# A change to a kernel

A Trainium2 kernel in raw Bass. Each change is traced through the code before it is run; then its result is given, and at the end why.

## The inputs

From the reference program:

~~~python
D_MODEL = 2048
BATCH = 1
SEQ = 256
DEPTH = 1
CHUNK = 64
SB_HEADS = 16
SB_HEAD_DIM = 64
SB_WIDTH = SB_HEADS * SB_HEAD_DIM
SB_QBLOCK = 128
SW_Q_HEADS = 16
SW_KV_HEADS = 2
SW_HEAD_DIM = 64
SW_GROUP = SW_Q_HEADS // SW_KV_HEADS
SW_WIDTH = SW_Q_HEADS * SW_HEAD_DIM
SW_KV_WIDTH = SW_KV_HEADS * SW_HEAD_DIM
SW_WINDOW = 128
SW_WINDOW_CHUNKS = SW_WINDOW // CHUNK
SW_BAND = SW_WINDOW_CHUNKS * CHUNK
MIX_WIDTH = SB_WIDTH + SW_WIDTH
IN_SPLITS = (SB_WIDTH, 2 * SB_WIDTH, 3 * SB_WIDTH, 3 * SB_WIDTH + SW_WIDTH,
             3 * SB_WIDTH + SW_WIDTH + SW_KV_WIDTH)
IN_COLS = 3 * SB_WIDTH + SW_WIDTH + 2 * SW_KV_WIDTH
REL_BUCKETS = 32
REL_MAX_DIST = 128
N_GROUPS = 4
EXPERTS_PER_GROUP = 8
N_EXPERTS = N_GROUPS * EXPERTS_PER_GROUP
TOP_K_IN_GROUP = 2
D_EXPERT = 512
DEEPNORM_ALPHA = (2.0 * DEPTH) ** 0.25
DEEPNORM_BETA = (8.0 * DEPTH) ** -0.25
NORM_EPS = 1e-5
NEG_INF = -1e30
kernel_name = "hymba_stickbreak_swa_sink_hmoe_deepnorm"
def setup_inputs(seed: int = 0) -> dict:
    key = jax.random.key(seed)
    ks = jax.random.split(key, 20)
    f32 = jnp.float32
    nrm = lambda k, shape, s: jax.random.normal(k, shape, f32) * s
    beta = DEEPNORM_BETA
    col_scale = jnp.concatenate([
        jnp.ones((2 * SB_WIDTH,), f32), jnp.full((SB_WIDTH,), beta, f32),
        jnp.ones((SW_WIDTH + SW_KV_WIDTH,), f32), jnp.full((SW_KV_WIDTH,), beta, f32)])
    return {
        "x": nrm(ks[0], (BATCH, SEQ, D_MODEL), 1.0),
        "rel_bias": nrm(ks[1], (REL_BUCKETS, SW_Q_HEADS), 0.3),
        "w_in": nrm(ks[2], (DEPTH, D_MODEL, IN_COLS), D_MODEL ** -0.5) * col_scale,
        "sb_out_gain": 1.0 + nrm(ks[3], (DEPTH, SB_WIDTH), 0.02),
        "sw_out_gain": 1.0 + nrm(ks[4], (DEPTH, SW_WIDTH), 0.02),
        "sw_sinks": nrm(ks[5], (DEPTH, SW_Q_HEADS), 0.5),
        "w_out": nrm(ks[6], (DEPTH, MIX_WIDTH, D_MODEL), MIX_WIDTH ** -0.5 * beta),
        "ln1_g": 1.0 + nrm(ks[7], (DEPTH, D_MODEL), 0.02),
        "ln1_b": nrm(ks[8], (DEPTH, D_MODEL), 0.02),
        "w_router_group": nrm(ks[9], (DEPTH, D_MODEL, N_GROUPS), D_MODEL ** -0.5),
        "b_router_group": nrm(ks[10], (DEPTH, N_GROUPS), 0.01),
        "w_router_expert": nrm(ks[11], (DEPTH, D_MODEL, N_EXPERTS), D_MODEL ** -0.5),
        "b_router_expert": nrm(ks[12], (DEPTH, N_GROUPS, EXPERTS_PER_GROUP), 0.01),
        "w_exp_gate": nrm(ks[13], (DEPTH, N_EXPERTS, D_MODEL, D_EXPERT), D_MODEL ** -0.5),
        "w_exp_up": nrm(ks[14], (DEPTH, N_EXPERTS, D_MODEL, D_EXPERT), D_MODEL ** -0.5 * beta),
        "w_exp_down": nrm(ks[15], (DEPTH, N_EXPERTS, D_EXPERT, D_MODEL), D_EXPERT ** -0.5 * beta),
        "ln2_g": 1.0 + nrm(ks[16], (DEPTH, D_MODEL), 0.02),
        "ln2_b": nrm(ks[17], (DEPTH, D_MODEL), 0.02),
    }
def setup_inputs(seed=0):
    import zlib
    import numpy as np
    out = dict(_drawn_inputs(seed))
    spreads = {}
    factors = {'sb_out_gain': 7.067,
     'sw_out_gain': 6.271,
     'sw_sinks': 8.0,
     'ln1_g': 2.679,
     'b_router_group': 8.0,
     'b_router_expert': 8.0,
     'ln2_g': 2.903,
     'ln2_b': 2.827}
    for name, (base, spread) in spreads.items():
        noise = np.random.default_rng([zlib.crc32(name.encode()), seed]).standard_normal(out[name].shape)
        drawn = base * np.exp(spread * noise) if base else spread * noise
        out[name] = __import__('jax').numpy.asarray(drawn.astype(out[name].dtype))
    for name, factor in factors.items():
        out[name] = (out[name] * factor).astype(out[name].dtype)
    return out
~~~

## The kernel

This version passes the check below. Parts that the changes do not touch are left out, as marked.

~~~python
import math
from contextlib import ExitStack
import numpy as np
import concourse.bass as bass
from concourse import mybir
D = 2048
T = 256
P = 128
KD = D // P
TA = T // P
HEADS = 16
HD = 64
PAIRS = HEADS // 2
KV = 2
BAND = 192
BUCKETS = 32
GROUPS = 4
PER_GROUP = 8
EXPERTS = GROUPS * PER_GROUP
DE = 512
FT = DE // P
SLOTS = 64
ROUNDS = T // SLOTS
ALPHA = 2.0 ** 0.25
EPS = 1e-5
ROUTED = GROUPS + EXPERTS
NEG = -1e30
CHUNK = 2048
RING = 12
AHEAD = 1
ZW = T + P
QB0, KA0, VA0 = 3072, 1024, 2048
KVB0 = 4096
C_ID, C_UI, C_LT, C_ONE, C_CAP, C_IOTA, C_REV, C_MH, C_OH = 0, 128, 256, 384, 512, 640, 896, 904, 908
C_END = C_OH + 320
def shape_constants():
# ... lines 37 to 40 left out
    c[:, C_LT:C_LT + P] = r[:, None] < r[None, :]
    c[:, C_ONE:C_ONE + P] = 1.0
    c[:, C_CAP:C_CAP + P] = np.where(r[:, None] < r[None, :], 0.0, NEG)
    c[:, C_IOTA:C_IOTA + T] = 1 + np.arange(T)[None, :]
# ... lines 45 to 60 left out
def hybrid_block(nc, consts, x, rel_bias, w_in, gains, sinks, w_out, ln1_g, ln1_b, ln1_cols,
                 w_router, b_rg, b_re, w_gate, w_up, w_down, ln2_g, ln2_b, out):
    f32, f32r, bf16, i32 = mybir.dt.float32, mybir.dt.float32r, mybir.dt.bfloat16, mybir.dt.int32
    ALU, ACT, AX = mybir.AluOpType, mybir.ActivationFunctionType, mybir.AxisListType
# ... lines 65 to 72 left out
    with ExitStack() as ctx:
        def sb(name, shape, dt=f32):
            return ctx.enter_context(nc.sbuf_tensor(name, shape, dt))
        def sem(name):
            return ctx.enter_context(nc.semaphore(name))
        def arenas(scope, suffix, dt):
            return [scope.enter_context(nc.sbuf_tensor(name + suffix, shape, dt)) for name, shape in (
                ("ring", [P, RING, CHUNK]), ("xt_arena", [P, KD * T]), ("ot_arena", [P, KD * T]),
                ("hx", [P, TA, D]),
                ("ln_gb", [P, 2, D]))]
        with ExitStack() as rounded:
            ring_r, xt_arena_r, ot_arena_r, hx_r, ln_gb_r = arenas(rounded, "_r", f32r)
        ring, xt_arena, ot_arena, hx, ln_gb = arenas(ctx, "", f32)
        y_arena = sb("y_arena", [P, TA * D])
        cst = sb("cst", [P, C_END])
        attention = sb("attention", [P, 2 * (P + BAND) + 6 * ZW + 5 * T])
        kv_arena = sb("kv_arena", [P, 3 * T])
        sq_arena = sb("sq_arena", [P, 3 * T])
        attention_columns = [0]
        def part(n):
            attention_columns[0] += n
            return attention[:, attention_columns[0] - n:attention_columns[0]]
# ... lines 95 to 104 left out
        sq_acc = sq_arena[:, T:3 * T].rearrange("p (e t) -> p e t", e=2)
        o_raw = sb("o_raw", [P, 2, T])
        small = sb("small", [P, 256])
        oh_bf = sb("oh_bf", [96, 320], bf16)
        max_i = sb("max_i", [P, 1], i32)
        xT = xt_arena[:, :].rearrange("p (k t) -> p k t", t=T)
        x1T = ot_arena[:, :].rearrange("p (k t) -> p k t", t=T)
        y_slots = xt_arena[:, 0:2048]
        oT = ot_arena[:, :].rearrange("p (k t) -> p k t", t=T)
        xg = ot_arena[:, 0:2048].rearrange("p (k s) -> p k s", s=2 * SLOTS)
        hid = xt_arena[:, 2048:2560]
        silu = xt_arena[:, 2560:3072]
        hid_t = xt_arena[:, 3072:3584].rearrange("p (j s) -> p j s", s=2 * SLOTS)
        onehot = ot_arena[:, 2816:3072].rearrange("p (a s) -> p a s", a=TA)
        gated = ot_arena[:, 3072:3328].rearrange("p (a s) -> p a s", a=TA)
        gated_t = ot_arena[:, 3328:3584].rearrange("p (a t) -> p a t", a=TA)
        rankm = ot_arena[:, 3584:3648].rearrange("p (a e) -> p a e", a=TA)
        gates = ot_arena[:, 3648:3712].rearrange("p (a e) -> p a e", a=TA)
        chosen = ot_arena[:, 3712:3776].rearrange("p (a e) -> p a e", a=TA)
        y = y_arena[:, :].rearrange("p (a d) -> p a d", a=TA)
        bias_b = y_arena[:, 0:HEADS * BAND].rearrange("p (h j) -> p h j", h=HEADS)
        probs_b = y_arena[:, HEADS * BAND:HEADS * BAND + 2 * ZW].rearrange("p (e w) -> p e w", e=2)
        w_r = kv_arena[:, 0:KD * ROUTED].rearrange("p (k c) -> p k c", c=ROUTED)
        w_r_b = sq_arena[:, 0:KD * ROUTED].rearrange("p (k c) -> p k c", c=ROUTED)
        logits_t = sq_arena[:, 0:T]
        extra = [xt_arena[:, :].rearrange("p (u n) -> p u n", u=2), y_arena[:, :].rearrange("p (u n) -> p u n", u=2),
                 ln_gb[:, :, :], attention[:, 0:2 * CHUNK].rearrange("p (u n) -> p u n", u=2)]
        wkvb = ot_arena[:, :].rearrange("p (k c) -> p k c", c=T)
        x_hi = hx_r[:, :, :].rearrange("p a (k t) -> p (a k) t", t=T)
        x_lo = ln_gb_r[:, :, :].rearrange("p a (k t) -> p (a k) t", t=T)
        o_hi = xt_arena_r[:, :].rearrange("p (k t) -> p k t", t=T)
        o_lo = ot_arena_r[:, :].rearrange("p (k t) -> p k t", t=T)
        def w_hi(c):
            return ring_r[:, 8 + c % 4, :]
        def w_lo(slot):
            return ring_r[:, slot, :]
        ident, incl = cst[:, C_ID:C_ID + P], cst[:, C_UI:C_UI + P]
        lower, ones = cst[:, C_LT:C_LT + P], cst[:, C_ONE:C_ONE + P]
        cap, iota = cst[:, C_CAP:C_CAP + P], cst[:, C_IOTA:C_IOTA + T]
        rev = cst[:, C_REV:C_REV + PER_GROUP]
        sinks_sb = small[:, 0:16]
        rel3 = small[:, 32:48]
        neg_max = small[:, 48:52].rearrange("p (e a) -> p e a", e=2)
        sums = small[:, 52:56].rearrange("p (e a) -> p e a", e=2)
        sink_e = small[:, 56:60].rearrange("p (e a) -> p e a", e=2)
        row_max = small[:, 60:64].rearrange("p (e a) -> p e a", e=2)
        rms = small[:, 64:68]
        mean_var = small[:, 68:72].rearrange("p (a s) -> p a s", a=TA)
        rstd = small[:, 72:74]
        shift = small[:, 74:76]
        stats = small[:, 80:128].rearrange("p (a c s) -> p a c s", a=TA, c=4)
        router_bias = small[:, 128:164]
        ln1_t = small[:, 164:196]
        rel_r = softp[0:96, 0:16]
        rel_hi = sb("rel_hi", [96, 16], bf16)
        rel_mid = sb("rel_mid", [96, 16], bf16)
        rel_lo = sb("rel_lo", [96, 16], bf16)
        rel_parts = sb("rel_parts", [96, 16], bf16)
        route = o_raw[:, :, :].rearrange("p e t -> p (e t)")
        router_columns = [0]
        def routing(n):
            router_columns[0] += n
            return route[:, router_columns[0] - n:router_columns[0]]
        def by_tile(ap):
            return ap.rearrange("p (a c) -> p a c", a=TA)
        logits, logits_base = by_tile(routing(TA * ROUTED)), by_tile(routing(TA * ROUTED))
        sum_g, sum_b = routing(ROUTED), routing(ROUTED)
        part_g, part_b = routing(ROUTED), routing(ROUTED)
        parts = route[:, 6 * ROUTED:8 * ROUTED]
        g_max, g_off, g_exp, g_sum = routing(TA), routing(TA * GROUPS), routing(TA * GROUPS), routing(TA)
        g_hot = by_tile(routing(TA * GROUPS))
        picked = routing(EXPERTS * TA).rearrange("p (a g e) -> p a g e", a=TA, g=GROUPS)
        e_log = by_tile(routing(TA * PER_GROUP))
        hot = [by_tile(routing(TA * PER_GROUP)) for _ in range(2)]
        e_max = [routing(TA) for _ in range(2)]
        first_of, e_off, e_exp, total = routing(TA), routing(TA), routing(TA), routing(TA)
        gate = [routing(TA) for _ in range(2)]
        either, gate_row, gate_row2 = (by_tile(routing(TA * PER_GROUP)), by_tile(routing(TA * PER_GROUP)),
                                       by_tile(routing(TA * PER_GROUP)))
        max_f = sb("max_f", [P, 1])
        bank = [ctx.enter_context(nc.psum_tensor(f"bank{i}", [P, 512], f32)) for i in range(8)]
        consts_in, small_in, rel_in, kvb_in = sem("consts_in"), sem("small_in"), sem("rel_in"), sem("kvb_in")
        x_in = [sem(f"x_in{q}") for q in range(4)]
        chunk_in = [sem(f"chunk_in{n}") for n in range(8)]
        ln_in, router_in, out_done = sem("ln_in"), sem("router_in"), sem("out_done")
        rel_step, rel_ready, bias_mm, bias_ready = sem("rel_step"), sem("rel_ready"), sem("bias_mm"), sem("bias_ready")
        xt_mm, xt_act, xt_dve = sem("xt_mm"), sem("xt_act"), sem("xt_dve")
        kb_mm, vb_mm, kb_ready, vb_ready = sem("kb_mm"), sem("vb_mm"), sem("kb_ready"), sem("vb_ready")
        pool_setup, x_scaled = sem("pool_setup"), sem("x_scaled")
        x_hi_ready, x_lo_ready = sem("x_hi_ready"), sem("x_lo_ready")
        hi_ready = [sem(f"hi_ready{c}") for c in range(4)]
        lo_ready = [sem(f"lo_ready{c}") for c in range(4)]
        qb_mm, ka_mm, qa_mm, va_mm = sem("qb_mm"), sem("ka_mm"), sem("qa_mm"), sem("va_mm")
        vt_mm, vt_ready = sem("vt_mm"), sem("vt_ready")
        qb_ready, ka_ready, qa_ready, va_ready = sem("qb_ready"), sem("ka_ready"), sem("qa_ready"), sem("va_ready")
        logits_mm, biased, maxed, neg_max_ready = sem("logits_mm"), sem("biased"), sem("maxed"), sem("neg_max_ready")
        exp_b, den_step, probs_ready = sem("exp_b"), sem("den_step"), sem("probs_ready")
        pt_mm, pt_ready, z_mm, abs_ready = sem("pt_mm"), sem("pt_ready"), sem("z_mm"), sem("abs_ready")
        exp_abs, log_ready, sp_raw, sp_ready = sem("exp_abs"), sem("log_ready"), sem("sp_raw"), sem("sp_ready")
        cum_mm, expo_raw, expo_ready, a_ready = sem("cum_mm"), sem("expo_raw"), sem("expo_ready"), sem("a_ready")
        ob_mm, ob_raw, oa_mm, oa_raw = sem("ob_mm"), sem("ob_raw"), sem("oa_mm"), sem("oa_raw")
        sq_b, sq_a, sq_done, ot_ready = sem("sq_b"), sem("sq_a"), sem("sq_done"), sem("ot_ready")
        ss_mm, rms_step, rms_ready = sem("ss_mm"), sem("rms_step"), sem("rms_ready")
        mix_mm, mix_a, mix_b, mix_stats = sem("mix_mm"), sem("mix_a"), sem("mix_b"), sem("mix_stats")
        ln_pow, parts_ready = sem("ln_pow"), sem("parts_ready")
        o_hi_ready, o_lo_ready = sem("o_hi_ready"), sem("o_lo_ready")
        out_hi_ready, out_lo_pool, out_lo_dve = sem("out_hi_ready"), sem("out_lo_pool"), sem("out_lo_dve")
        ln_step, ln_stat, y_init = sem("ln_step"), sem("ln_stat"), sem("y_init")
        normed = [sem(f"normed{n}") for n in range(2)]
        gained_pool, gained_dve = [sem(f"gained_pool{n}") for n in range(2)], [sem(f"gained_dve{n}") for n in range(2)]
        out_pool, out_dve = [sem(f"out_pool{n}") for n in range(2)], [sem(f"out_dve{n}") for n in range(2)]
        x1t_mm, x1t_ready, sums_mm, sums_read = sem("x1t_mm"), sem("x1t_ready"), sem("sums_mm"), sem("sums_read")
        router_mm, router_ready, logits_tr = sem("router_mm"), sem("router_ready"), sem("logits_tr")
        route_step, route_exp, chosen_ready = sem("route_step"), sem("route_exp"), sem("chosen_ready")
        gmax_ready, emax_ready = sem("gmax_ready"), sem("emax_ready")
        rank_mm, count_mm, count_ready = sem("rank_mm"), sem("count_mm"), sem("count_ready")
        duo_in = [sem(f"duo_in{n}") for n in range(RING // 2)]
        extra_in = [sem(f"extra_in{n}") for n in range(4)]
        duo_used = sem("duo_used")
        onehot_ready, gated_ready = sem("onehot_ready"), sem("gated_ready")
        gather_mm, xg_act, xg_dve = sem("gather_mm"), sem("xg_act"), sem("xg_dve")
        gt_mm, gt_ready = sem("gt_mm"), sem("gt_ready")
        silu_ready, hid_ready = sem("silu_ready"), sem("hid_ready")
        hidt_mm, hidt_ready = sem("hidt_mm"), sem("hidt_ready")
        slots_act, slots_dve = sem("slots_act"), sem("slots_dve")
        back_mm, y_added, y_stats = sem("back_mm"), sem("y_added"), sem("y_stats")
        GAIN_POOL, GAIN_DVE = ((0, 3, 4), ()), ((1, 2, 5, 6, 7), (0, 1, 2, 3, 4, 5, 6, 7))
        BIAS_POOL, BIAS_DVE = ((0, 3, 4, 1, 2), (0, 1, 3, 4, 6)), ((5, 6, 7), (2, 5, 7))
        def chunk(buf, n):
            a, c = divmod(n, 4)
            return buf[:, a, 512 * c:512 * c + 512]
        def wait_gained(eng, ln, n):
            if n in GAIN_POOL[ln]:
                eng.wait_ge(gained_pool[ln], GAIN_POOL[ln].index(n) + 1)
            else:
                eng.wait_ge(gained_dve[ln], GAIN_DVE[ln].index(n) + 1)
        def wait_chunk(eng, ln, n):
            if n in BIAS_POOL[ln]:
                eng.wait_ge(out_pool[ln], BIAS_POOL[ln].index(n) + 1)
            else:
                eng.wait_ge(out_dve[ln], BIAS_DVE[ln].index(n) + 1)
        def wait_layernorm(eng, ln):
            eng.wait_ge(out_pool[ln], len(BIAS_POOL[ln]))
            eng.wait_ge(out_dve[ln], len(BIAS_DVE[ln]))
        def ln_gain(eng, ln, buf, n, gains_at, done):
            eng.wait_ge(normed[ln], n + 1)
            eng.tensor_tensor(chunk(buf, n), chunk(buf, n), gains_at(n % 4), ALU.mult).then_inc(done[ln], 1)
        def ln_bias(eng, ln, buf, n, done):
            wait_gained(eng, ln, n)
            c = n % 4
            eng.tensor_tensor(chunk(buf, n), chunk(buf, n), ln_gb[:, 1, 512 * c:512 * c + 512], ALU.add).then_inc(done[ln], 1)
        def loaded_gain(c):
            return ln_gb[:, 0, 512 * c:512 * c + 512]
        DUOS = 12
        HALF_RING = RING // 2
        EARLY_PLACES = [("slot", g) for g in range(6)] + [("extra", n) for n in range(4)] + \
            [("slot", g) for g in range(6)] + [("extra", n) for n in (2, 3)] + [("slot", g) for g in range(6)]
        def early_place(g):
            kind, n = EARLY_PLACES[g]
            fills = EARLY_PLACES[:g + 1].count((kind, n))
            if kind == "extra":
                return extra[n], extra_in[n], 16 * fills
            return ring[:, 2 * n:2 * n + 2, :], duo_in[n], 16 * fills
        def fullest(eng):
            eng.wait_ge(count_ready, 1)
            return eng.value_load(max_i[0:1, 0:1], min_val=0, max_val=T)
        def overflow_rounds(eng, most, round_of_experts):
            with eng.If(most > SLOTS):
                with eng.Fori(1, ROUNDS) as r:
                    round_of_experts(r)
        block = ctx.enter_context(nc.Block())
        @block.sync
        def _(sp):
            sp.dma_start(cst[:, :], consts).then_inc(consts_in, 16)
            for q in range(4):
                sp.dma_start(hx[:, :, 512 * q:512 * q + 512], x_v[:, :, 512 * q:512 * q + 512]).then_inc(x_in[q], 16)
            sp.dma_start(wkvb, w_in_v[:, :, KVB0:KVB0 + 2 * P]).then_inc(kvb_in, 16)
            PROJECTED = (qb_mm, ka_mm, qa_mm, vt_mm)
            def pair_chunks(s, u, reuse):
                for c in ((2, 0, 1, 3) if reuse else range(4)):
                    col = (QB0, KA0, 0, VA0)[c]
                    if reuse:
                        sp.wait_ge(PROJECTED[c], s - 1)
                    slot = 4 * u + c
                    sp.dma_start(ring[:, slot, :].rearrange("p (k c) -> p k c", c=P),
                                 w_in_v[:, :, col:col + P * PAIRS][:, :, ds(P * s, P)]).then_inc(chunk_in[slot], 16)
            pair_chunks(0, 0, False)
            pair_chunks(1, 1, False)
            with sp.Fori(1, PAIRS // 2) as i:
                for u in range(2):
                    pair_chunks(2 * i + u, u, True)
            def ring_duo(slot):
                return ring[:, 2 * slot:2 * slot + 2, :]
            def load_duo(pair, d, to, done):
                if d < 8:
                    src = (w_gate_v if d % 2 == 0 else w_up_v)[ds(pair, 1), :, :, (d // 2) * CHUNK:(d // 2 + 1) * CHUNK]
                    sp.dma_start(to, src.rearrange("o p u n -> p (o u) n")).then_inc(done, 16)
                else:
                    src = w_down_v[ds(pair, 1), :, :, :, DE * (d - 8):DE * (d - 7)]
                    sp.dma_start(to.rearrange("p u (j n) -> p u j n", j=FT),
                                 src.rearrange("o p u j n -> p (o u) j n")).then_inc(done, 16)
            def early_duo(g):
                place, arrived, _ = early_place(g)
                load_duo(g // DUOS, g % DUOS, place, arrived)
            for n in range(16):
# ... lines 310 to 317 left out
                if n == 7:
                    sp.wait_ge(qa_mm, PAIRS)
                    for q in range(4):
                        sp.dma_start(hx[:, :, 512 * q:512 * q + 512],
                                     x_v[:, :, 512 * q:512 * q + 512]).then_inc(x_in[q], 16)
                    sp.dma_start(ln_gb[:, 0, :], ln1_g[0].partition_broadcast(P)).then_inc(ln_in, 16)
# ... lines 324 to 343 left out
            def pairs(first, last, before):
                with sp.Fori(first, last) as i:
                    for d in range(DUOS):
                        sp.wait_ge(duo_used, DUOS * i + before + (d - HALF_RING + 1))
                        load_duo(i, d, ring_duo(d % HALF_RING), duo_in[d % HALF_RING])
            pairs(2, EXPERTS // 2, 0)
            def more(r):
                pairs(0, EXPERTS // 2, r * (DUOS * EXPERTS // 2))
# ... lines 352 to 361 left out
        def _(pool):
# ... lines 363 to 367 left out
            def low_parts(n, u, c):
                pool.wait_ge(hi_ready[c], n + 1)
                pool.tensor_tensor(w_lo(4 * u + c), ring[:, 4 * u + c, :], w_hi(c), ALU.subtract).then_inc(lo_ready[c], 1)
            def square(s, which, raw_ready, done):
                pool.wait_ge(raw_ready, s + 1 + AHEAD)
                pool.wait_ge(sq_done, 2 * s + (1 - which) + AHEAD)
                pool.tensor_tensor(squares[:, :], o_raw[:, which, :], o_raw[:, which, :], ALU.mult).then_inc(done, 1)
                pool.wait_ge(done, s + 1 + AHEAD)
                pool.tensor_tensor(sq_acc[:, which, :], sq_acc[:, which, :], squares[:, :], ALU.add).then_inc(sq_done, 1)
            def pair(s, u, last):
                low_parts(s + 1, 1 - u, 0)
                low_parts(s + 1, 1 - u, 1)
                square(s, 1, ob_raw, sq_b)
                if last:
                    square(s, 0, oa_raw, sq_a)
                low_parts(s + 1, 1 - u, 2)
                low_parts(s + 1, 1 - u, 3)
                if not last:
                    square(s, 0, oa_raw, sq_a)
# ... lines 387 to 393 left out
            def out_low_parts(n):
                pool.wait_ge(out_hi_ready, n - 3)
                pool.tensor_tensor(w_lo(n % 8), ring[:, n % 8, :], w_hi(n), ALU.subtract).then_inc(out_lo_pool, 1)
            pool.wait_ge(rms_step, 1)
            pool.tensor_tensor(rms, rms, cst[:, C_MH:C_MH + 4], ALU.pow).then_inc(rms_ready, 1)
            for n in range(4, 16, 2):
                out_low_parts(n)
            def ln_power(ln):
                pool.wait_ge(ln_step, 3 * ln + 3)
                pool.tensor_tensor(rstd, rstd, cst[:, C_MH:C_MH + 2], ALU.pow).then_inc(ln_pow, 1)
            ln_power(0)
            pool.wait_ge(ln_in, 32)
            for n in GAIN_POOL[0]:
                ln_gain(pool, 0, hx, n, loaded_gain, gained_pool)
                ln_bias(pool, 0, hx, n, out_pool)
            for n in BIAS_POOL[0][len(GAIN_POOL[0]):]:
                ln_bias(pool, 0, hx, n, out_pool)
            pool.wait_ge(duo_used, 8)
            for n in range(TA * 4):
                wait_chunk(pool, 0, n)
                pool.tensor_scalar(chunk(y, n), chunk(hx, n), ALPHA, None, ALU.mult).then_inc(y_init, 1)
            ln_power(1)
            pool.wait_ge(ln_in, 64)
            for n in BIAS_POOL[1]:
                ln_bias(pool, 1, y, n, out_pool)
        @block.scalar
        def _(act):
            def copy(dst, src):
                return act.activation(dst, src, ACT.Copy)
# ... lines 423 to 440 left out
            def high_parts(n, u, c):
                act.wait_ge(chunk_in[4 * u + c], 8 * n + (16 - 8 * u))
                copy(w_hi(c), ring[:, 4 * u + c, :]).then_inc(hi_ready[c], 1)
# ... lines 444 to 456 left out
            def scale_qb(s):
                act.wait_ge(qb_mm, s + 1)
                act.mul(qb_sb[:, :], bank[4][:, 0:T], HD ** -0.5).then_inc(qb_ready, 1)
            def o_high_parts(g):
                copy(o_hi[:, 2 * g:2 * g + 2, :], oT[:, 2 * g:2 * g + 2, :]).then_inc(o_hi_ready, 1)
# ... lines 462 to 489 left out
                    for g in range(2):
                        o_high_parts(g)
                else:
                    high_parts(s + 1, 1 - u, 2)
                act.wait_ge(vt_mm, s + 1)
                copy(vt_sb[:, :], bank[7][:, 0:T]).then_inc(vt_ready, 1)
                act.wait_ge(ob_mm, s + 1)
                act.wait_ge(sq_b, s + AHEAD)
                act.wait_ge(ot_ready, 2 * s + AHEAD)
                copy(o_raw[:, 1, :], bank[1][:, 0:T]).then_inc(ob_raw, 1)
                if last:
                    o_high_parts(2)
                act.wait_ge(va_mm, s + 1)
                copy(va_sb[:, :, :].rearrange("p a c -> p (a c)"), bank[7][:, T:2 * T]).then_inc(va_ready, 1)
                for e in range(2):
                    act.wait_ge(expo_ready, 4 * s + 2 * e + 2)
                    act.activation(zbuf[:, e, :], zbuf[:, e, :], ACT.Exp).then_inc(a_ready, 1)
                if not last:
                    high_parts(s + 1, 1 - u, 3)
                    scale_qb(s + 1)
                act.wait_ge(oa_mm, s + 1)
                act.wait_ge(sq_a, s + AHEAD)
                copy(o_raw[:, 0, :], bank[3][:, 0:T]).then_inc(oa_raw, 1)
            scale_qb(0)
            with act.Fori(0, PAIRS // 2 - 1) as i:
                for u in range(2):
                    pair(2 * i + u, u, False)
            for u in range(2):
                pair(PAIRS - 2 + u, u, u == 1)
            def out_high_parts(n):
                act.wait_ge(mix_mm, n - 3)
                act.wait_ge(chunk_in[n % 8], 16 * (4 + n // 8 + 1))
                copy(w_hi(n), ring[:, n % 8, :]).then_inc(out_hi_ready, 1)
            high_parts(PAIRS, 0, 2)
            act.wait_ge(ot_ready, 2 * PAIRS + AHEAD)
            for g in range(3, 8):
                o_high_parts(g)
            high_parts(PAIRS, 0, 3)
            for q in range(4):
                act.wait_ge(x_in[q], 32)
                act.mul(hx[:, :, 512 * q:512 * q + 512], hx[:, :, 512 * q:512 * q + 512], ALPHA).then_inc(x_scaled, 1)
            for n in range(4, 16):
                out_high_parts(n)
            for g in range(8):
                act.wait_ge(x1t_mm, g + 1)
                copy(x1T[:, 2 * g:2 * g + 2, :].rearrange("p k t -> p (k t)"),
                     bank[4 + g % 4][:, :]).then_inc(x1t_ready, 1)
            def norm(ln, buf, n):
                a = n // 4
                act.activation(chunk(buf, n), chunk(buf, n), ACT.Identity, bias=shift[:, a:a + 1],
                               scale=rstd[:, a:a + 1]).then_inc(normed[ln], 1)
            act.wait_ge(ln_stat, 1)
            for n in range(3):
                norm(0, hx, n)
            act.wait_ge(router_mm, 1)
            for rows in (slice(0, ROUTED), slice(64, 64 + ROUTED)):
                copy(logits_t[rows, :], bank[0][rows, 0:T]).then_inc(router_ready, 1)
            for n in range(3, TA * 4):
                norm(0, hx, n)
            act.wait_ge(gmax_ready, 1)
            act.activation(g_exp, g_off, ACT.Exp).then_inc(route_exp, 1)
            act.wait_ge(emax_ready, 1)
            act.activation(e_exp, e_off, ACT.Exp).then_inc(route_exp, 1)
            def experts(base):
                with act.Fori(0, EXPERTS // 2) as p:
                    i = base + p
                    for b in (0, 2):
                        act.wait_ge(gather_mm, 4 * i + b + 1)
                        copy(xg[:, 4 * b:4 * b + 4, :].rearrange("p k s -> p (k s)"), bank[4 + b][:, :]).then_inc(xg_act, 1)
                    act.wait_ge(gt_mm, i + 1)
                    copy(gated_t[:, :, :].rearrange("p a t -> p (a t)"), bank[1][:, 0:T]).then_inc(gt_ready, 1)
                    act.wait_ge(duo_used, DUOS * i + 8)
                    act.activation(silu, bank[2][:, :], ACT.Silu).then_inc(silu_ready, 1)
                    act.wait_ge(hidt_mm, i + 1)
                    copy(hid_t[:, :, :].rearrange("p j s -> p (j s)"), bank[0][:, :]).then_inc(hidt_ready, 1)
                    for c in (0, 2, 3):
                        act.wait_ge(duo_used, DUOS * i + (9 + c))
                        copy(y_slots[:, 512 * c:512 * c + 512], bank[4 + c][:, :]).then_inc(slots_act, 1)
            most = fullest(act)
            experts(0)
            overflow_rounds(act, most, lambda r: experts(16 * r))
            act.wait_ge(ln_stat, 2)
            for n in range(TA * 4):
                norm(1, y, n)
        @block.vector
        def _(dve):
            steps = [0]
            def link(semaphore, ins):
                steps[0] += 1
                ins.then_inc(semaphore, 1)
                dve.wait_ge(semaphore, steps[0])
            dve.wait_ge(consts_in, 16)
            dve.tensor_copy(oh_bf[:, :], cst[0:96, C_OH:C_OH + 320]).then_inc(rel_ready, 1)
            dve.wait_ge(rel_in, 48)
            link(rel_step, dve.tensor_copy(rel_hi[:, :], rel3[0:96, :]))
            link(rel_step, dve.tensor_tensor(rel_r, rel3[0:96, :], rel_hi[:, :], ALU.subtract))
            link(rel_step, dve.tensor_copy(rel_mid[:, :], rel_r))
            link(rel_step, dve.tensor_tensor(rel_r, rel_r, rel_mid[:, :], ALU.subtract))
            link(rel_step, dve.tensor_copy(rel_lo[:, :], rel_r))
            for part, src in enumerate((rel_hi, rel_mid, rel_lo)):
                rows = slice(part * BUCKETS, (part + 1) * BUCKETS)
                dve.tensor_copy(rel_parts[rows, :], src[rows, :]).then_inc(rel_ready, 1)
            for g in range(1, 8, 2):
                dve.wait_ge(xt_mm, g + 1)
                dve.tensor_copy(xT[:, 2 * g:2 * g + 2, :].rearrange("p k t -> p (k t)"),
                                bank[7][:, :]).then_inc(xt_dve, 1)
            for b in range(6):
                dve.wait_ge(bias_mm, b + 1)
                dve.tensor_copy(bias_b[:, :, 32 * b:32 * b + 32],
                                bank[b][:, :].rearrange("p (j h) -> p h j", h=HEADS)).then_inc(bias_ready, 1)
            dve.wait_ge(bias_ready, 6)
            dve.memset(bias_b[0:64, :, P:BAND], NEG).then_inc(bias_ready, 1)
            dve.memset(bias_b[64:128, :, 0:HD], NEG).then_inc(bias_ready, 1)
            for g in range(8):
                dve.wait_ge(x_hi_ready, g + 1)
                if g == 7:
                    dve.wait_ge(xt_dve, 4)
                dve.tensor_tensor(x_lo[:, 2 * g:2 * g + 2, :], xT[:, 2 * g:2 * g + 2, :], x_hi[:, 2 * g:2 * g + 2, :],
                                  ALU.subtract).then_inc(x_lo_ready, 1)
            dve.wait_ge(bias_ready, 8)
            dve.wait_ge(small_in, 16 * 5)
            for ahead in (expo_raw, ot_ready):
                dve.sem_inc(ahead, AHEAD)
            def o_low_parts(g):
                dve.wait_ge(o_hi_ready, g + 1)
                dve.tensor_tensor(o_lo[:, 2 * g:2 * g + 2, :], oT[:, 2 * g:2 * g + 2, :], o_hi[:, 2 * g:2 * g + 2, :],
                                  ALU.subtract).then_inc(o_lo_ready, 1)
            def pair(s, last):
                for e in range(2):
                    dve.wait_ge(logits_mm, 2 * s + e + 1)
                    dve.tensor_tensor(logits_b[:, e, 0:P], bank[3 + e][:, 0:P],
                                      bias_b[:, ds(2 * s + e, 1), HD:BAND].rearrange("p o j -> p (o j)"),
                                      ALU.add).then_inc(biased, 1)
                    dve.tensor_tensor(logits_b[:, e, P:P + BAND], bank[3 + e][:, P:P + BAND],
                                      bias_b[:, ds(2 * s + e, 1), :].rearrange("p o j -> p (o j)"),
                                      ALU.add).then_inc(biased, 1)
                    dve.wait_ge(biased, 4 * s + 2 * e + 2)
                    dve.reduce_max(row_max[:, e, 0:1], logits_b[:, e, 0:P], AX.X).then_inc(maxed, 1)
                    dve.reduce_max(row_max[:, e, 1:2], logits_b[:, e, P:P + BAND], AX.X).then_inc(maxed, 1)
                    dve.wait_ge(maxed, 4 * s + 2 * e + 2)
                    dve.tensor_scalar(neg_max[:, e, :], row_max[:, e, :], sinks_sb[:, ds(2 * s + e, 1)], -1.0,
                                      ALU.max, ALU.mult).then_inc(neg_max_ready, 1)
                for e in range(2):
# ... lines 633 to 649 left out
                def gain(which, raw_ready):
                    dve.wait_ge(raw_ready, s + 1 + AHEAD)
                    dve.tensor_scalar(oT[:, ds(s + 8 * which, 1), :].rearrange("p o t -> p (o t)"),
                                      o_raw[:, which, :],
                                      small[:, ds(s + 16 + 8 * which, 1)], None, ALU.mult).then_inc(ot_ready, 1)
# ... lines 655 to 676 left out
            def out_low_parts(n):
                dve.wait_ge(out_hi_ready, n - 3)
                dve.tensor_tensor(w_lo(n % 8), ring[:, n % 8, :], w_hi(n), ALU.subtract).then_inc(out_lo_dve, 1)
# ... lines 680 to 683 left out
            def column(ap, n):
                return ap.rearrange("p (k o) -> p k o", o=1).to_broadcast([P, KD, n])
# ... lines 686 to 693 left out
            for dc in range(4):
                dve.wait_ge(x_scaled, dc + 1)
                b0 = 4 * (1 - dc % 2)
                for which, done in ((0, mix_a), (1, mix_b)):
# ... lines 698 to 702 left out
                    for a in range(TA):
                        part = hx[:, a, 512 * dc:512 * dc + 512]
                        dve.scalar_tensor_tensor(part, bank[b0 + 2 * which + a][:, :],
                                                 rms[:, 2 * which + a:2 * which + a + 1], part,
                                                 ALU.mult, ALU.add).then_inc(done, 1)
                dve.wait_ge(mix_b, 2 * dc + 2)
                for a in range(TA):
                    dve.bn_stats(stats[:, a, dc, :], hx[:, a, 512 * dc:512 * dc + 512]).then_inc(mix_stats, 1)
            def layernorm_stats(ln):
                for a in range(TA):
                    dve.bn_aggr(mean_var[:, a, :], stats[:, a, :, :].rearrange("p c s -> p (c s)")).then_inc(ln_step, 1)
                dve.wait_ge(ln_step, 3 * ln + 2)
                dve.tensor_scalar(rstd, mean_var[:, :, 1], EPS, None, ALU.add).then_inc(ln_step, 1)
                dve.wait_ge(ln_pow, ln + 1)
                dve.scalar_tensor_tensor(shift, mean_var[:, :, 0], -1.0, rstd, ALU.mult, ALU.mult).then_inc(ln_stat, 1)
            dve.wait_ge(sums_mm, 1)
            dve.tensor_copy(sum_g, bank[1][:, 0:ROUTED]).then_inc(sums_read, 1)
            dve.tensor_tensor(sum_b, bank[1][:, ROUTED:2 * ROUTED], router_bias, ALU.add).then_inc(sums_read, 1)
            dve.wait_ge(mix_stats, 8)
            layernorm_stats(0)
            dve.wait_ge(sums_read, 2)
            dve.wait_ge(ln_stat, 1)
            dve.wait_ge(ln_in, 32)
            steps[0] = 0
            def step(ins):
                link(route_step, ins)
            def tiles(ap, n):
                return ap.rearrange("p (a o) -> p a o", o=1).to_broadcast([P, TA, n])
            def gain1(n):
                ln_gain(dve, 0, hx, n, loaded_gain, gained_dve)
            for a in range(TA):
                step(dve.scalar_tensor_tensor(logits_base[:, a, :], sum_g, shift[:, a:a + 1], sum_b, ALU.mult, ALU.add))
            gain1(1)
            gain1(2)
            dve.wait_ge(logits_tr, 2)
            for a in range(TA):
                ins = dve.scalar_tensor_tensor(logits[:, a, :], bank[1 + a][:, P:P + ROUTED],
                                               rstd[:, a:a + 1], logits_base[:, a, :], ALU.mult, ALU.add)
                steps[0] += 1
                ins.then_inc(route_step, 1)
            dve.wait_ge(route_step, steps[0])
            g_log = logits[:, :, 0:GROUPS]
            step(dve.reduce_max(g_max, g_log, AX.X))
            dve.tensor_tensor(by_tile(g_off), g_log, tiles(g_max, GROUPS), ALU.subtract).then_inc(gmax_ready, 1)
            step(dve.tensor_tensor(g_hot, g_log, tiles(g_max, GROUPS), ALU.is_equal))
            rev_g = rev[:, 0:GROUPS].rearrange("p (o g) -> p o g", o=1).to_broadcast([P, TA, GROUPS])
            rev_e = rev.rearrange("p (o e) -> p o e", o=1).to_broadcast([P, TA, PER_GROUP])
            step(dve.tensor_tensor(g_hot, g_hot, rev_g, ALU.mult))
            step(dve.reduce_max(first_of, g_hot, AX.X))
            step(dve.tensor_tensor(g_hot, g_hot, tiles(first_of, GROUPS), ALU.is_equal))
            of_group = [P, TA, GROUPS, PER_GROUP]
            hot_group = g_hot.rearrange("p a (g o) -> p a g o", o=1).to_broadcast(of_group)
            step(dve.tensor_tensor(picked, logits[:, :, GROUPS:ROUTED].rearrange("p a (g e) -> p a g e", g=GROUPS),
                                   hot_group, ALU.mult))
            step(dve.reduce_sum(e_log, picked.rearrange("p a g e -> p a e g"), AX.X))
            for k in range(2):
                step(dve.reduce_max(e_max[k], e_log, AX.X))
                step(dve.tensor_tensor(hot[k], e_log, tiles(e_max[k], PER_GROUP), ALU.is_equal))
                step(dve.tensor_tensor(hot[k], hot[k], rev_e, ALU.mult))
                step(dve.reduce_max(first_of, hot[k], AX.X))
                step(dve.tensor_tensor(hot[k], hot[k], tiles(first_of, PER_GROUP), ALU.is_equal))
                if k == 0:
                    step(dve.scalar_tensor_tensor(e_log, hot[k], NEG, e_log, ALU.mult, ALU.add))
            dve.tensor_tensor(e_off, e_max[1], e_max[0], ALU.subtract).then_inc(emax_ready, 1)
            step(dve.tensor_tensor(either, hot[0], hot[1], ALU.add))
            by_group = "p a (g e) -> p a g e"
            dve.tensor_tensor(chosen.rearrange(by_group, g=GROUPS), hot_group,
                              either.rearrange("p a (o e) -> p a o e", o=1).to_broadcast(of_group),
                              ALU.mult).then_inc(chosen_ready, 1)
            gain1(5)
            dve.wait_ge(chosen_ready, 1)
            dve.wait_ge(rank_mm, 1)
            step(dve.scalar_tensor_tensor(rankm, by_tile(bank[3][:, 0:TA * EXPERTS]), 1.0, chosen, ALU.add, ALU.mult))
            def one_hots(p, slots, gated_too):
                for u in range(2):
                    for a in range(TA):
                        rank = ot_arena[:, ds(2 * p + (3584 + 32 * a + u), 1)]
                        gate = ot_arena[:, ds(2 * p + (3648 + 32 * a + u), 1)]
                        to = (gated if gated_too else onehot)[:, a, SLOTS * u:SLOTS * u + SLOTS]
                        if gated_too:
                            dve.tensor_scalar(to, slots, rank, gate, ALU.is_equal, ALU.mult).then_inc(gated_ready, 1)
                        else:
                            dve.tensor_scalar(to, slots, rank, None, ALU.is_equal).then_inc(onehot_ready, 1)
            first_slots = iota[:, 0:SLOTS]
            one_hots(0, first_slots, False)
            ln_bias(dve, 0, hx, 5, out_dve)
            for n in (6, 7):
                gain1(n)
                ln_bias(dve, 0, hx, n, out_dve)
            dve.wait_ge(route_exp, 2)
            step(dve.reduce_sum(g_sum, by_tile(g_exp), AX.X))
            step(dve.scalar_tensor_tensor(total, e_exp, 1.0, g_sum, ALU.add, ALU.mult))
            step(dve.reciprocal(gate[0], total))
            step(dve.tensor_tensor(gate[1], gate[0], e_exp, ALU.mult))
            step(dve.tensor_tensor(gate_row, hot[0], tiles(gate[0], PER_GROUP), ALU.mult))
            step(dve.tensor_tensor(gate_row2, hot[1], tiles(gate[1], PER_GROUP), ALU.mult))
            step(dve.tensor_tensor(gate_row, gate_row, gate_row2, ALU.add))
            step(dve.tensor_tensor(gates.rearrange(by_group, g=GROUPS), hot_group,
                                   gate_row.rearrange("p a (o e) -> p a o e", o=1).to_broadcast(of_group), ALU.mult))
            one_hots(0, first_slots, True)
            dve.wait_ge(count_mm, 1)
            step(dve.reduce_max(max_f[:, :], bank[0][:, 0:EXPERTS], AX.X))
            dve.tensor_copy(max_i[:, :], max_f[:, :]).then_inc(count_ready, 1)
            for ahead in (y_added, y_stats):
                dve.sem_inc(ahead, AHEAD)
            def experts(base, slots):
                with dve.Fori(0, EXPERTS // 2) as p:
                    i = base + p
                    for b in (1, 3):
                        dve.wait_ge(gather_mm, 4 * i + b + 1)
                        dve.tensor_copy(xg[:, 4 * b:4 * b + 4, :].rearrange("p k s -> p (k s)"),
                                        bank[4 + b][:, :]).then_inc(xg_dve, 1)
                    dve.wait_ge(silu_ready, i + 1)
                    dve.tensor_tensor(hid, silu, bank[3][:, :], ALU.mult).then_inc(hid_ready, 1)
                    one_hots(p + 1, slots, False)
                    one_hots(p + 1, slots, True)
                    dve.wait_ge(duo_used, DUOS * i + 10)
                    dve.tensor_copy(y_slots[:, 512:1024], bank[5][:, :]).then_inc(slots_dve, 1)
                    dve.wait_ge(y_init, TA * 4)
                    dve.wait_ge(y_stats, 8 * i + AHEAD)
                    for n in range(9):
                        if n < 8:
                            c, a = divmod(n, TA)
                            part = y[:, a, 512 * c:512 * c + 512]
                            dve.wait_ge(back_mm, 8 * i + n + 1)
                            dve.tensor_tensor(part, part, bank[n % 4][:, :], ALU.add).then_inc(y_added, 1)
                        if n > 0:
                            c, a = divmod(n - 1, TA)
                            dve.wait_ge(y_added, 8 * i + (n + AHEAD))
                            dve.bn_stats(stats[:, a, c, :], y[:, a, 512 * c:512 * c + 512]).then_inc(y_stats, 1)
                dve.wait_ge(y_stats, 8 * base + (8 * (EXPERTS // 2) + AHEAD))
            most = fullest(dve)
            experts(0, first_slots)
            def more(r):
                slots = iota[:, ds(SLOTS * r, SLOTS)]
                one_hots(0, slots, False)
                one_hots(0, slots, True)
                experts(16 * r, slots)
            overflow_rounds(dve, most, more)
            layernorm_stats(1)
            def gain2(n):
                ln_gain(dve, 1, y, n, loaded_gain, gained_dve)
            dve.wait_ge(ln_in, 64)
            for n in range(TA * 4):
                gain2(n)
                if n in BIAS_DVE[1]:
                    ln_bias(dve, 1, y, n, out_dve)
        @block.tensor
        def _(pe):
            mm = pe.matmul
            pe.wait_ge(consts_in, 16)
            for g in range(8):
                if g % 2 == 0:
                    pe.wait_ge(x_in[g // 2], 16)
                if g >= 2:
                    pe.wait_ge(xt_dve if g % 2 else xt_act, g // 2)
                for kk in range(2):
                    for a in range(TA):
                        k = 2 * g + kk
                        last = pe.transpose(bank[6 + g % 2][:, T * kk + P * a:T * kk + P * a + P],
                                            hx[:, a, P * k:P * k + P], ident)
                last.then_inc(xt_mm, 1)
            pe.wait_ge(rel_ready, 4)
# ... lines 866 to 882 left out
            def project(s, u, c, to, done):
                pe.wait_ge(lo_ready[c], s + 1)
                hi = w_hi(c).rearrange("p (k c) -> p k c", c=P)
                lo = w_lo(4 * u + c).rearrange("p (k c) -> p k c", c=P)
                for k in range(KD):
                    mm(to[:, 0:T], hi[:, k, :], x_hi[:, k, :], start=(k == 0), stop=False)
                    mm(to[:, 0:T], hi[:, k, :], x_lo[:, k, :], start=False, stop=False)
                    last = mm(to[:, 0:T], lo[:, k, :], x_hi[:, k, :], start=False, stop=(k == KD - 1))
                last.then_inc(done, 1)
# ... lines 892 to 949 left out
                def weighted(to, values_of, weights, e, tile):
                    cols, w = ((0, T), weights[:, e, 0:T]) if tile == 0 else ((P, T), weights[:, e, T:ZW])
                    return mm(to[64 * e:64 * e + 64, cols[0]:cols[1]], values_of, w,
                              start=(tile == 0), stop=True, skip_group_check=True)
# ... lines 954 to 1004 left out
            def transpose_pair(g):
# ... lines 1006 to 1011 left out
                for kk in range(2):
                    for a in range(TA):
                        k = 2 * g + kk
                        last = pe.transpose(bank[4 + g % 4][:, T * kk + P * a:T * kk + P * a + P],
                                            hx[:, a, P * k:P * k + P], ident)
                last.then_inc(x1t_mm, 1)
            def route_pair(g):
                pe.wait_ge(x1t_ready, g + 1)
                for kk in range(2):
                    last = mm(bank[0][64 * kk:64 * kk + ROUTED, 0:T], w_r[:, 2 * g + kk, :], x1T[:, 2 * g + kk, :],
                              start=(g == 0), stop=(g == 7))
                return last
# ... lines 1024 to 1047 left out
            def pair_of_experts(i, r, early):
                def duo(d):
                    if early:
                        place, arrived, signals = early_place(DUOS * i + d)
                        pe.wait_ge(arrived, signals)
                        return place
                    slot = d % HALF_RING
                    pe.wait_ge(duo_in[slot], 32 * i + 16 * (d // HALF_RING))
                    return ring[:, 2 * slot:2 * slot + 2, :]
                def gather(b):
                    for kk in range(4):
                        for a in range(TA):
                            last = mm(bank[4 + b][:, P * kk:P * kk + P], hx[:, a, 4 * b + kk:D:KD],
                                      onehot[:, a, :], start=(a == 0), stop=(a == TA - 1))
                    last.then_inc(gather_mm, 1)
                def gate_up(d):
                    w = duo(d)
                    if d % 2 == 0:
                        pe.wait_ge((xg_act, xg_dve)[d // 2 % 2], 2 * i + d // 4 + 1)
                    for kk in range(4):
                        k = 4 * (d // 2) + kk
                        for u in range(2):
                            rows = slice(SLOTS * u, SLOTS * u + SLOTS)
                            last = mm(bank[2 + d % 2][rows, :], xg[:, k, rows], w[:, u, DE * kk:DE * kk + DE],
                                      start=(k == 0), stop=(k == KD - 1))
                    last.then_inc(duo_used, 1)
# ... lines 1074 to 1094 left out
                def back(c):
                    if c == 1:
                        pe.wait_ge(slots_dve, i + 1)
                    else:
                        pe.wait_ge(slots_act, 3 * i + (1, 0, 2, 3)[c])
                    for a in range(TA):
                        n = TA * c + a
                        if n >= 4:
                            pe.wait_ge(y_added, 8 * i + (n - 3) + AHEAD)
                        mm(bank[n % 4][:, :], gated_t[:, a, :], y_slots[:, 512 * c:512 * c + 512],
                           start=True, stop=True).then_inc(back_mm, 1)
# ... lines 1106 to 1120 left out
            def experts(r, from_pair):
                with pe.Fori(from_pair, EXPERTS // 2) as p:
                    pair_of_experts(16 * r + p, r, False)
# ... lines 1124 to 1128 left out
_INS = ["x", "rel_bias", "w_in", "gains", "sw_sinks", "w_out", "ln1_g", "ln1_b", "ln1_cols",
        "w_router", "b_router_group", "b_router_expert", "w_exp_gate", "w_exp_up", "w_exp_down", "ln2_g", "ln2_b"]
def kernel(**inputs):
# ... lines 1132 to 1142 left out
    for name, a in [("shape_constants", shape_constants())] + [(n, inputs[n]) for n in _INS]:
        a = _np.ascontiguousarray(a)
        arrays[f"in_{name}"] = a
        args.append(nc.dram_tensor(f"in_{name}", a.shape, _mybir.dt.from_np(a.dtype), kind="ExternalInput").ap())
    args.append(nc.dram_tensor("out_0", (1, T, D), _mybir.dt.float32, kind="ExternalOutput").ap())
# ... lines 1148 to 1151 left out
~~~

## The check

Each version is built for the chip and then run in the instruction-level simulator with its race detector on. The run must end, and the outputs must be finite and agree with the reference within bounds. A version can fail by a data race, a semaphore race, a deadlock, NaN or inf, wrong values, a read of memory that it has not written, or a refusal by the build. The simulator fills memory that was never written with NaN and refuses most reads of bytes that still belong to an earlier tile. The race detector takes semaphore waits and drains, with what follows from them, as order. Queue order serves between TensorE's matmuls and transposes, except in the row-tile case below; on another engine it does not order a compute instruction's write after an earlier compute instruction's read, whatever the distance. It also counts as data races, when nothing orders them, two engines on one PSUM bank and 32-partition quadrant, reads included; two matmuls from different row tiles of one tiling mode into one bank and quadrant; and two Pool instructions in which different Q7 cores both read or both write the same 16 partitions, the cores being counted from each operand's start partition. A wait on an engine's compute instruction covers its earlier compute instructions. Most reads of SBUF or PSUM bytes last written under another tensor's name are refused, padding included.

## Change 1, to the kernel above

~~~diff
--- before.py
+++ after.py
@@ -224,12 +224,13 @@
         onehot_ready, gated_ready = sem("onehot_ready"), sem("gated_ready")
         gather_mm, xg_act, xg_dve = sem("gather_mm"), sem("xg_act"), sem("xg_dve")
         gt_mm, gt_ready = sem("gt_mm"), sem("gt_ready")
+        silu_table = sem("silu_table")
         silu_ready, hid_ready = sem("silu_ready"), sem("hid_ready")
         hidt_mm, hidt_ready = sem("hidt_mm"), sem("hidt_ready")
         slots_act, slots_dve = sem("slots_act"), sem("slots_dve")
         back_mm, y_added, y_stats = sem("back_mm"), sem("y_added"), sem("y_stats")
         GAIN_POOL, GAIN_DVE = ((0, 3, 4), ()), ((1, 2, 5, 6, 7), (0, 1, 2, 3, 4, 5, 6, 7))
-        BIAS_POOL, BIAS_DVE = ((0, 3, 4, 1, 2), (0, 1, 3, 4, 6)), ((5, 6, 7), (2, 5, 7))
+        BIAS_POOL, BIAS_DVE = ((0, 3, 4, 1, 2, 5), (0, 1, 3, 4, 6)), ((6, 7), (2, 5, 7))
         def chunk(buf, n):
             a, c = divmod(n, 4)
             return buf[:, a, 512 * c:512 * c + 512]
@@ -558,6 +559,8 @@
                         copy(xg[:, 4 * b:4 * b + 4, :].rearrange("p k s -> p (k s)"), bank[4 + b][:, :]).then_inc(xg_act, 1)
                     act.wait_ge(gt_mm, i + 1)
                     copy(gated_t[:, :, :].rearrange("p a t -> p (a t)"), bank[1][:, 0:T]).then_inc(gt_ready, 1)
+                    act.activation(silu[:, 0:1], cst[:, C_ONE:C_ONE + 1], ACT.Silu).then_inc(silu_table, 1)
+                    act.wait_ge(silu_table, i + 1)
                     act.wait_ge(duo_used, DUOS * i + 8)
                     act.activation(silu, bank[2][:, :], ACT.Silu).then_inc(silu_ready, 1)
                     act.wait_ge(hidt_mm, i + 1)
@@ -785,7 +788,6 @@
                             dve.tensor_scalar(to, slots, rank, None, ALU.is_equal).then_inc(onehot_ready, 1)
             first_slots = iota[:, 0:SLOTS]
             one_hots(0, first_slots, False)
-            ln_bias(dve, 0, hx, 5, out_dve)
             for n in (6, 7):
                 gain1(n)
                 ln_bias(dve, 0, hx, n, out_dve)
~~~

### Trace

1. The hunks:
- A new semaphore `silu_table` is created.
- `BIAS_POOL[0]` becomes `(0, 3, 4, 1, 2, 5)` and `BIAS_DVE[0]` becomes `(6, 7)`. This touches hx chunk 5, `out_pool[0]` and `out_dve[0]`.
- ACT's `experts` loop gains a Silu ACTIVATE from cst column 384 into `silu[:, 0:1]`, plus a wait on `silu_table`. Both stand ahead of the wait on `duo_used`.
- DVE loses `ln_bias(dve, 0, hx, 5, out_dve)`.

2. Counts of `silu_table`: one increment per trip with `i = base + p`. Trip i=0 waits for 1, i=7 for 8, i=15 for 16. An overflow round starts at base 16r with 16r increments already made, so it waits for 16r+1. ACT is the only writer and the only waiter. The counts agree, and the wait orders the one-column write before the full Silu write.

3. Operands: `cst[:, C_ONE:C_ONE + 1]` is column 384, filled by the line `c[:, C_ONE:C_ONE + P] = 1.0` and loaded by the first DMA. Its shape is [128,1] fp32 in SBUF, as is the output, so it is legal for ScalarE. Long before this loop, PE waited on `consts_in` before `xt_mm`, and ACT follows PE through later counts such as `x1t_mm`.

4. The moved bias. Pool's list after `GAIN_POOL[0]` is now 1, 2, 5. For n=5, `wait_gained` takes the DVE branch: index 2 in `(1, 2, 5, 6, 7)`, so it waits for `gained_dve[0] >= 3`. DVE issues gain1(1), gain1(2), gain1(5) in that order, so the third increment is chunk 5's. Is there a cycle? gain1(5) waits for `normed[0] >= 6`, which ACT supplies after `router_mm`. The DVE steps before it wait on ACT and PE counts, and no printed one waits on a Pool bias. No cycle appears.

5. Consumers of that bias: `wait_chunk` for 5 now gives `out_pool[0] >= 6`. Chunks 6 and 7 become `out_dve[0] >= 1` and 2, matching the remaining DVE order. `wait_layernorm` uses the tuple lengths, 6 and 2. The helper indices all follow the edit. The SP and PE lines that call these helpers are left out. The DVE code after the removed line reads neither hx chunk 5 nor its count. This hunk closes.

6. The new write's bytes: `silu = xt_arena[:, 2560:3072]`, so the write hits xt_arena column 2560 on all 128 partitions. Does an earlier iteration still read silu? DVE reads it into `hid`, then increments `hid_ready`. ACT's previous trip ended after `act.wait_ge(hidt_mm, i + 1)`, the transposes of hid. The PE lines tying `hidt_mm` to `hid_ready` are in the left-out part, so steady trips appear ordered subject to those lines.

7. What else occupies column 2560 on the first trip? `extra[0]` is `xt_arena[:, :]` viewed as `p u n` with u=2, so u=1 covers columns 2048 to 4095, and column 2560 is `extra[0][:, 1, 512]`. `EARLY_PLACES` lists six slots and then extras 0 to 3, so g=6 is extra 0. `early_duo(6)` calls `load_duo(0, 6, extra[0], extra_in[0])`, a gate-weight DMA into all of xt_arena.

8. Who reads it? For pair 0, `duo(6)` returns `extra[0]`, and `gate_up(6)` uses `w[:, u, DE * kk:DE * kk + DE]`. With u=1 and kk=1 that is columns 512 to 1023 of the second half, which includes column 2560. Its completion brings `duo_used` to 7, and gate_up(7) brings it to 8.

9. Is the new write held behind that read? Before the change, ACT's first write to silu came after `act.wait_ge(duo_used, DUOS * i + 8)`, that is 8 at i=0. The new write precedes that line. ACT's earlier waits in trip 0 are `gather_mm >= 1`, `gather_mm >= 3` and `gt_mm >= 1`, besides `count_ready` through `fullest`. Gathers feed xg, which gate_up needs, so those counts precede gate_up(6). Only `gt_mm` could imply more: its increment lies in the left-out part of `pair_of_experts`. It signals transposes of `gated` into bank 1, whose input DVE finishes before the expert loop. No printed dependence puts it after gate_up(7). An engine-specific wait of 8 kept after the gt copy would add nothing if it did.

10. The consequence: ACT can write Silu(1), about 0.73, into a gate weight column while the weight DMA is landing or before PE reads it. Write against read, and write against DMA write, both lack an order. The Trainium skill's overview page says engines run in parallel and synchronise only through semaphores, and `silu_table` is ACT's own. Later trips lack the hazard, since extra 0 is filled only once.

11. Weighing: the bias move and the semaphore counts are sound. The table preload lifts a write above the wait that guarded xt_arena while it still holds duo 6. The values would also be damaged, but the unordered access is met first. The residual doubt is the unseen position of `gt_mm`. The forecast is a data race on xt_arena column 2560 in the first expert pair.

Verdict before the run: it fails with a data race (chance of passing: 7 in 100).

### Result

The version failed with a data race.

~~~text
RaceCondition: Single-core race (core 0)
WRITE(xt_arena) without proper synchronization with prior op WRITE(xt_arena) that updates extra_in0 to 16, but this WRITE only waited on extra_in0 >= 0. The prior op is SDMA packets on HWDGE queue of SP (qSPDynamicHW) engines 0,1,2,3,4,5,6,7,8,9,10,11,12,13,14,15 (#69 on engine 0).
Prior Instruction I-184 :  SP DMACopy out=[dt.float32@xt_arena_set:[[4096, 128], [2048, 2], [1, 2048]]] in=[dt.float32@in_w_exp_gate_set+6144:[[8192, 128], [1048576, 2], [1, 2048]]] queue=qSPDynamicHW mode=Copy oob_is_err=True cce_op=AluOpType.bypass single_packet=False ant_dge_precooked=True  update:S[extra_in0]+=16
Current Instruction I-1048 : ACT Activation out=[dt.float32@xt_arena_set+2560:[[4096, 128], [1, 1]]] in=[dt.float32@cst_set+384:[[1228, 128], [1, 1]], 0, 1, 0] func=ActivationFunctionType.Silu  update:S[silu_table]++1
~~~

## Trying a fix

Steps 7 to 10 found it. I-184, the SP DMA updating `extra_in0` to 16, is `load_duo(0, 6, ...)`: source offset 6144 is 3 * `CHUNK`. I-1048 is ACT's Silu at `xt_arena` column 2560. The early ACTIVATE needs a destination outside `xt_arena`.

~~~diff
--- before.py
+++ after.py
@@ -183,4 +183,5 @@
                                        by_tile(routing(TA * PER_GROUP)))
         max_f = sb("max_f", [P, 1])
+        silu_scratch = sb("silu_scratch", [P, 1])
         bank = [ctx.enter_context(nc.psum_tensor(f"bank{i}", [P, 512], f32)) for i in range(8)]
         consts_in, small_in, rel_in, kvb_in = sem("consts_in"), sem("small_in"), sem("rel_in"), sem("kvb_in")
@@ -560,5 +561,5 @@
                     act.wait_ge(gt_mm, i + 1)
                     copy(gated_t[:, :, :].rearrange("p a t -> p (a t)"), bank[1][:, 0:T]).then_inc(gt_ready, 1)
-                    act.activation(silu[:, 0:1], cst[:, C_ONE:C_ONE + 1], ACT.Silu).then_inc(silu_table, 1)
+                    act.activation(silu_scratch[:, :], cst[:, C_ONE:C_ONE + 1], ACT.Silu).then_inc(silu_table, 1)
                     act.wait_ge(silu_table, i + 1)
                     act.wait_ge(duo_used, DUOS * i + 8)
~~~

The early Silu now writes a column that nothing else touches, and its wait on `silu_table` orders it before the next trip's write. The full Silu keeps its `duo_used` wait. The new cost is one [P, 1] tensor; the printed allocations come to about 212,000 of about 212,800 bytes per partition, so it should fit unless left-out lines allocate more. The moved bias of chunk 5 has matching counts, with left-out callers as a small risk. Chance of passing: 90 in 100.

The patched version passed the check.

The pass confirms that a destination outside `xt_arena` removes the conflict and that the [P, 1] tensor fits, which the forecast could not settle over left-out allocations; no chip ran the patched version. This cures the fault and adds no wait: the early Silu stays ahead of the `duo_used` wait, at the price of one small tensor. The moved bias of chunk 5 and the `silu_table` counts passed together with it; no run tested either alone.

## Why change 1 failed

What protected `silu` before the change was `act.wait_ge(duo_used, DUOS * i + 8)`, ahead of ACT's first write to it. Reaching 8 implies that PE waited on `extra_in[0]`, ran `gate_up(6)` and finished the eighth duo. The deciding rule, engines ordered only through semaphores, is the Trainium skill's; the missing wait is in the code and the message.

A chip would be exposed too: the skill says unsynchronised access to one memory is a real hazard. If the write lands after the DMA and before PE's read, a gate weight in each partition is replaced; that timing is not run.

The trace in hindsight. Steps 7 to 10 decided it, with step 7 naming the DMA that the message names and step 10 the write against its write. Step 4's list of what DVE waits on omits Pool's `ln_pow`, which Pool raises ahead of its biases, so no cycle follows. Step 9 left `gt_mm` open, as its increment is in a left-out part; the result settles that it gives no order after the arrival of duo 6. The message shows the write against the DMA's write; the write against PE's read is likely but not reported. Step 6's remark on later trips rested on left-out PE lines, and step 5 on left-out SP and PE lines; the pass of the patched version, which keeps the moved bias and the semaphore counts, agrees with steps 2, 4 and 5.

To carry over. When an instruction that writes memory, such as one that warms a table, is placed ahead of an existing wait, check every name that aliases its output's bytes, prefetch places included, and whether that wait was what kept the bytes free.
